# Reordering of the mixer's output projection and the hand-off into the second FFN across all four compute engines

A Trainium2 kernel in raw Bass, reviewed for correctness before it was run.

## The reference

~~~python
import math
import jax, jax.numpy as jnp
from jax import lax
import numpy as np
D_MODEL = 1024
BATCH = 1
SEQ = 512
DEPTH = 2
D_MIX = D_MODEL
D_CONV = D_MIX // 2
CONV_WIDTH = 31
CONV_PAD = CONV_WIDTH // 2
HEAD_DIM = 64
N_Q_HEADS = (D_MIX - D_CONV) // HEAD_DIM
N_KV_HEADS = 2
GQA_GROUP = N_Q_HEADS // N_KV_HEADS
D_ATTN = N_Q_HEADS * HEAD_DIM
D_KV = N_KV_HEADS * HEAD_DIM
D_IN = 2 * D_CONV + D_ATTN + 2 * D_KV
WINDOW = 128
BLOCK = 128
D_FF = 2816
EPS = 1e-6
kernel_name = "hybrid_conformer_conv_swa_alibi_macaron"
def alibi_slopes(n_heads):
    return np.asarray([2.0 ** (-8.0 * (h + 1) / n_heads) for h in range(n_heads)], dtype=np.float32)
def rmsnorm(x, g):
    xf = x.astype(jnp.float32)
    y = xf * lax.rsqrt(jnp.mean(xf * xf, axis=-1, keepdims=True) + EPS)
    return (y * g.astype(jnp.float32)).astype(x.dtype)
def layernorm(x, g, b):
    xf = x.astype(jnp.float32)
    mu = jnp.mean(xf, axis=-1, keepdims=True)
    var = jnp.mean(jnp.square(xf - mu), axis=-1, keepdims=True)
    y = (xf - mu) * lax.rsqrt(var + EPS)
    return (y * g.astype(jnp.float32) + b.astype(jnp.float32)).astype(x.dtype)
def swiglu(x, w_gate, w_up, w_down):
    return (jax.nn.silu(x @ w_gate) * (x @ w_up)) @ w_down
def conformer_conv(u, conv_w, conv_b, ln_g, ln_b):
    a, gate = jnp.split(u, 2, axis=-1)
    h = a * jax.nn.sigmoid(gate)
    h = lax.conv_general_dilated(
        h, conv_w[:, None, :].astype(h.dtype),
        window_strides=(1,), padding=[(CONV_PAD, CONV_PAD)],
        dimension_numbers=("NWC", "WIO", "NWC"),
        feature_group_count=D_CONV) + conv_b
    h = layernorm(h, ln_g, ln_b)
    return jax.nn.silu(h)
def windowed_gqa_sink(q, k, v, sink):
    B, S, _ = q.shape
    nb = S // BLOCK
    q = q.reshape(B, nb, BLOCK, N_KV_HEADS, GQA_GROUP, HEAD_DIM)
    pad = ((0, 0), (WINDOW, WINDOW), (0, 0))
    kp = jnp.pad(k, pad).reshape(B, nb + 2, BLOCK, N_KV_HEADS, HEAD_DIM)
    vp = jnp.pad(v, pad).reshape(B, nb + 2, BLOCK, N_KV_HEADS, HEAD_DIM)
    kb = jnp.concatenate([kp[:, 0:nb], kp[:, 1:nb + 1], kp[:, 2:nb + 2]], axis=2)
    vb = jnp.concatenate([vp[:, 0:nb], vp[:, 1:nb + 1], vp[:, 2:nb + 2]], axis=2)
    scale = 1.0 / math.sqrt(HEAD_DIM)
    scores = jnp.einsum("bnqkgd,bnskd->bnkgqs", q, kb).astype(jnp.float32) * scale
    dist = (jnp.arange(BLOCK)[:, None] + BLOCK) - jnp.arange(3 * BLOCK)[None, :]
    key_pos = jnp.arange(nb)[:, None] * BLOCK - BLOCK + jnp.arange(3 * BLOCK)[None, :]
    valid = (jnp.abs(dist) <= WINDOW)[None] & ((key_pos >= 0) & (key_pos < S))[:, None, :]
    slopes = jnp.asarray(alibi_slopes(N_Q_HEADS)).reshape(N_KV_HEADS, GQA_GROUP)
    bias = -slopes[:, :, None, None] * jnp.abs(dist).astype(jnp.float32)
    scores = jnp.where(valid[None, :, None, None], scores + bias[None, None], -jnp.inf)
    sink_b = sink.astype(jnp.float32).reshape(N_KV_HEADS, GQA_GROUP)[None, None, :, :, None, None]
    m = jnp.maximum(jnp.max(scores, axis=-1, keepdims=True), sink_b)
    p = jnp.exp(scores - m)
    denom = jnp.sum(p, axis=-1, keepdims=True) + jnp.exp(sink_b - m)
    o = jnp.einsum("bnkgqs,bnskd->bnqkgd", (p / denom).astype(v.dtype), vb)
    return o.reshape(B, S, D_ATTN)
def setup_inputs(seed: int = 0) -> dict:
    key = jax.random.key(seed)
    ks = jax.random.split(key, 24)
    f32 = jnp.float32
    def nrm(k, shape, scale):
        return jax.random.normal(k, shape, f32) * scale
    def gain(k, shape):
        return 1.0 + 0.02 * jax.random.normal(k, shape, f32)
    return {
        "x": jax.random.normal(ks[0], (BATCH, SEQ, D_MODEL), f32),
        "ffn1_norm": gain(ks[1], (DEPTH, D_MODEL)),
        "ffn1_w_gate": nrm(ks[2], (DEPTH, D_MODEL, D_FF), D_MODEL ** -0.5),
        "ffn1_w_up": nrm(ks[3], (DEPTH, D_MODEL, D_FF), D_MODEL ** -0.5),
        "ffn1_w_down": nrm(ks[4], (DEPTH, D_FF, D_MODEL), D_FF ** -0.5),
        "mix_norm": gain(ks[5], (DEPTH, D_MODEL)),
        "w_in": nrm(ks[6], (DEPTH, D_MODEL, D_IN), D_MODEL ** -0.5),
        "conv_w": nrm(ks[7], (DEPTH, CONV_WIDTH, D_CONV), CONV_WIDTH ** -0.5),
        "conv_b": nrm(ks[8], (DEPTH, D_CONV), 0.01),
        "conv_ln_g": gain(ks[9], (DEPTH, D_CONV)),
        "conv_ln_b": nrm(ks[10], (DEPTH, D_CONV), 0.01),
        "attn_sink": nrm(ks[11], (DEPTH, N_Q_HEADS), 0.5),
        "out_norm_conv": gain(ks[12], (DEPTH, D_CONV)),
        "out_norm_attn": gain(ks[13], (DEPTH, D_ATTN)),
        "w_out": nrm(ks[14], (DEPTH, D_MIX, D_MODEL), D_MIX ** -0.5),
        "ffn2_norm": gain(ks[15], (DEPTH, D_MODEL)),
        "ffn2_w_gate": nrm(ks[16], (DEPTH, D_MODEL, D_FF), D_MODEL ** -0.5),
        "ffn2_w_up": nrm(ks[17], (DEPTH, D_MODEL, D_FF), D_MODEL ** -0.5),
        "ffn2_w_down": nrm(ks[18], (DEPTH, D_FF, D_MODEL), D_FF ** -0.5),
        "final_norm": gain(ks[19], (D_MODEL,)),
    }
def reference(x, ffn1_norm, ffn1_w_gate, ffn1_w_up, ffn1_w_down, mix_norm, w_in,
              conv_w, conv_b, conv_ln_g, conv_ln_b, attn_sink, out_norm_conv,
              out_norm_attn, w_out, ffn2_norm, ffn2_w_gate, ffn2_w_up, ffn2_w_down,
              final_norm):
    c0 = 2 * D_CONV
    c1 = c0 + D_ATTN
    c2 = c1 + D_KV
    for l in range(DEPTH):
        x = x + 0.5 * swiglu(rmsnorm(x, ffn1_norm[l]), ffn1_w_gate[l], ffn1_w_up[l], ffn1_w_down[l])
        h = rmsnorm(x, mix_norm[l])
        u = h @ w_in[l]
        y_conv = conformer_conv(u[..., :c0], conv_w[l], conv_b[l], conv_ln_g[l], conv_ln_b[l])
        y_attn = windowed_gqa_sink(u[..., c0:c1], u[..., c1:c2], u[..., c2:], attn_sink[l])
        y = jnp.concatenate([rmsnorm(y_conv, out_norm_conv[l]),
                             rmsnorm(y_attn, out_norm_attn[l])], axis=-1)
        x = x + y @ w_out[l]
        x = x + 0.5 * swiglu(rmsnorm(x, ffn2_norm[l]), ffn2_w_gate[l], ffn2_w_up[l], ffn2_w_down[l])
    return rmsnorm(x, final_norm)
_drawn_inputs = setup_inputs
def setup_inputs(seed=0):
    import zlib
    import numpy as np
    out = dict(_drawn_inputs(seed))
    spreads = {}
    factors = {'ffn1_norm': 4.496,
     'conv_b': 3.895,
     'conv_ln_g': 12.707,
     'conv_ln_b': 27.69,
     'out_norm_conv': 18.704,
     'out_norm_attn': 16.702,
     'ffn2_norm': 7.03,
     'final_norm': 8.002}
    for name, (base, spread) in spreads.items():
        noise = np.random.default_rng([zlib.crc32(name.encode()), seed]).standard_normal(out[name].shape)
        drawn = base * np.exp(spread * noise) if base else spread * noise
        out[name] = __import__('jax').numpy.asarray(drawn.astype(out[name].dtype))
    for name, factor in factors.items():
        out[name] = (out[name] * factor).astype(out[name].dtype)
    return out
~~~

## The kernel before

This version passed the check below.

Parts that the change does not touch are left out, as marked.

~~~python
import math
from contextlib import ExitStack
import numpy as np
import concourse.bass as bass
from concourse import mybir
P = 128
D_MODEL, SEQ, DEPTH, D_FF = 1024, 512, 2, 2816
D_CONV, CONV_WIDTH, HEAD_DIM = 512, 31, 64
N_Q_HEADS, N_KV_HEADS = 8, 2
GROUP = N_Q_HEADS // N_KV_HEADS
CONV_PAD = CONV_WIDTH // 2
EPS = 1e-6
MASKED = 1e30
ND = D_MODEL // P
NF = D_FF // P
NC = D_CONV // P
NB = SEQ // P
RING = 4
LINE = 64
BANKS = 4
DOWN = (6, 6, 5, 5)
assert sum(DOWN) == NF
IN_TILES = ["g0", "a0", "g1", "a1", "g2", "a2", "g3", "a3", "k", "q0", "q1", "q2", "q3", "v"]
IN_SLOTS = [(t,) for t in range(12)] + [(12, 0), (12, 1), (13, 0), (13, 1)]
IN_BANKS = [0, 1, 4, 5]
SQUARE_BANKS = [4, 5, 6, 7]
ZERO_AHEAD, ZERO_BETWEEN = 8, 1
X_PARTS = [(0, 1), (1, 2), (2, 4), (4, 6), (6, 8)]
HALF = 4
SPARE_SQUARE, SPARE_ROOT = 3, 3
BY_POOL = 2
FFN_SLOTS, MIX_SLOTS = 2 * NF + 4 * ND, 24
LAYER_SLOTS = 2 * FFN_SLOTS + MIX_SLOTS
FFN_TURNS, MIX_TURNS = 2 * NF, 24
LAYER_TURNS = 2 * FFN_TURNS + MIX_TURNS
OUT_A_TURN, OUT_C_TURN = 16, 24
SCALED = [t for t, name in enumerate(IN_TILES) if name[0] in "gkq"]
assert LAYER_SLOTS % RING == 0 and LAYER_TURNS % BANKS == 0
STATS = ["ffn1", "mix", "mean", "var", "attn", "conv", "ffn2"]
ROOTS = ["ffn1", "mix", "var", "conv", "ffn2"]
SUMS = ["ffn1", "mix", "var", "conv", "ffn2"]
G_MIX, G_FFN2, G_NEXT = 0, 8, 16
CONV_W = 24
CONV_B = CONV_W + NC * CONV_WIDTH
LN_G, LN_B, G_CONV, G_ATTN = CONV_B + 4, CONV_B + 8, CONV_B + 12, CONV_B + 16
SINK = CONV_B + 20
N_PAR = SINK + N_Q_HEADS
ALU = mybir.AluOpType
ACT = mybir.ActivationFunctionType
# ... lines 50 to 57 left out
PROBS = 3
PT_SLOTS = 4
N_GROUPS = 2 * NB
N_UNITS = N_GROUPS * GROUP
UNITS = [(g, c) for g in range(N_GROUPS) for c in range(GROUP)]
LEAD = 3 * GROUP
SINK_AT = [0, 7, 15, 22]
DEN_IN = [0, 2, 4, 5]
RECIP_AT = [4, 13, 19, 24]
SPREAD_AT = [13, 21, 25, 31]
KEEP_AT = [14, 22, 26, 31]
EVICT_AT = [16, 22, 28, 32]
WEIGH_AT = {10: (0, 0), 11: (0, 1), 18: (1, 0), 19: (1, 1), 20: (1, 2), 26: (2, 0), 27: (2, 1), 28: (2, 2)}
# ... lines 71 to 79 left out
ATT = attention_turns()
ATT_BANK = [(6, 4, 5, 0)[k] if k < 4 else (6, 4, 5, 0)[k - 4] if k < 8 else (1, 6, 4, 5, 0)[(k - 8) % 5]
            for k in range(len(ATT))]
ATT_BANK[ATT["spread", NB - 1, 0]] = 6
TURNS = list(ATT)
ATT_BEFORE = [next((TURNS[j] for j in range(k - 1, -1, -1) if ATT_BANK[j] == ATT_BANK[k]), None)
              for k in range(len(ATT))]
V_TAPS = 21
P_TAPS = CONV_WIDTH - V_TAPS
V_ADDS = V_TAPS - 1
V_ORDER = ([(0, t) for t in range(1, 10)]
# ... lines 91 to 96 left out
V_NO = {tap: n for n, tap in enumerate(V_ORDER)}
MERGE_BEFORE = {(1, 12): 0, (2, 9): 1}
FIRST_TAP_AT = {1: 0, 3: 1, 7: 2, 10: 3}
V_SPREAD = [0, 3, 5, 6, 6, 7, 5, 6, 5, 5, 5, 5, 3, 1]
P_SPREAD = [0, 1, 3, 3, 3, 4, 4, 4, 4, 4, 4, 3, 3, 0]
ADD_SPREAD = [0, 1, 3, 3, 3, 3, 3, 3, 3, 3, 3, 2, 2, 2]
LATE_ADDS = [3, 3]
PRODUCTS = 10
LATE_TAPS = [0, 0] + [0, 1] * 5 + [1] * 8 + [3]
assert len(V_NO) == NC * V_ADDS and sum(V_SPREAD) + 2 + sum(LATE_TAPS) == NC * V_ADDS
assert sum(P_SPREAD) == sum(ADD_SPREAD) + sum(LATE_ADDS) == NC * P_TAPS
def encoder(nc, xT, first_gain, params, w_gu, w_down, w_in, w_out, out):
    with ExitStack() as ctx:
        def sb(name, shape, dt=F32, stack=ctx, align=32):
            return stack.enter_context(nc.sbuf_tensor(name, shape, dt, align_bytes=align))
        def sem(name):
            return ctx.enter_context(nc.semaphore(name))
# ... lines 114 to 170 left out
        LN_BANK = [6, 3, 6, 2]
# ... lines 172 to 178 left out
        bank = [ctx.enter_context(nc.psum_tensor(f"bank{i}", [P, SEQ], F32)) for i in range(8)]
# ... lines 180 to 290 left out
        FFNS = [(0, 0, 0, 0, "ffn1"), (FFN_SLOTS + MIX_SLOTS, FFN_TURNS + MIX_TURNS, NF, 2, "ffn2")]
        MIX_S, MIX_T = FFN_SLOTS, FFN_TURNS
# ... lines 293 to 299 left out
        V_SLOT = BANKS - 1
        block = ctx.enter_context(nc.Block())
        @block.sync
        def _(sp):
# ... lines 304 to 334 left out
            for l in range(DEPTH):
                ffn_loads(l, 0, 0)
                for s, (t, *half) in enumerate(IN_SLOTS):
                    width = 4 * P if half else 8 * P
                    start = 4 * P * half[0] if half else 0
                    src = w_in[bass.ds(l, 1), t, :, start:start + width].rearrange("o p n -> p (o n)")
                    load(l, MIX_S + s, s % RING, src, width)
                for s in range(8):
                    src = w_out[bass.ds(l, 1), s].rearrange("o p n -> p (o n)")
                    load(l, MIX_S + 16 + s, s % RING, src, 8 * P)
                ffn_loads(l, 1, FFN_SLOTS + MIX_SLOTS)
            out_v = out.rearrange("(k p) n -> p k n", p=P)
# ... lines 347 to 354 left out
        def _(pool):
# ... lines 356 to 365 left out
            nc.gpsimd.affine_select(out=dist[:], in_=dist[:], compare_op=ALU.is_ge, fill=MASKED, base=2 * P,
                                    pattern=[[-1, 3 * P]], channel_multiplier=1).then_inc(consts_p, 1)
            def low(l, n, r):
                pool.wait_ge(hi_made, slot_no(l, n) + 1)
                nc.gpsimd.tensor_tensor(w_lo[:, r, :], stage[:, r, :], w_hi[:, r, :].bitcast(F32),
# ... lines 371 to 378 left out
            def ffn_steps(l, base, next_prep, last):
                with pool.Fori(0, NF // 2) as i:
                    for j in range(4):
                        low(l, base + i * 4 + j + RING, j)
                at = base + 2 * NF
                for j in range(4):
                    low(l, at + RING + j, j)
                add_square(next_prep, 0, first=True)
                with pool.Fori(1, ND - 1) as m:
                    for j in range(4):
                        low(l, at + m * 4 + RING + j, j)
                    add_square(next_prep, m)
                if not last:
                    for j in range(4):
                        low(l, at + ND * 4 + j, j)
            pool.wait_ge(small_made, 1)
            pool.wait_ge(x_landed[3], 16)
# ... lines 396 to 401 left out
            for l in range(DEPTH):
                for j in range(0 if l else 2, RING):
                    low(l, j, j)
                ffn_steps(l, 0, prep_no(l, 1), last=False)
                def mix_low(s):
                    low(l, MIX_S + s + RING, s % RING)
                def add_products(first, count):
                    for n in range(first, first + count):
# ... lines 410 to 438 left out
                    mix_low(t)
                    add_products(done, ADD_SPREAD[t])
                    done += ADD_SPREAD[t]
                for t in (12, 13):
                    add_products(done, ADD_SPREAD[t])
                    done += ADD_SPREAD[t]
                sink_args(0)
                for g in range(N_GROUPS):
                    if g in (1, 3):
                        sink_args(g // 2 + 1)
                    if g in DEN_IN:
                        denominators(DEN_IN.index(g))
                    if g < len(LATE_ADDS):
                        add_products(done, LATE_ADDS[g])
                        done += LATE_ADDS[g]
                    if g == 1:
                        add_channel(1)
                    elif g == 4:
                        add_channel(2)
                    if g == 4:
                        sink_args(3)
                    if g >= 4:
                        mix_low(12 + g - 4)
                for s in range(4):
                    low(l, MIX_S + 16 + s + RING, s % RING)
                    for m in (2 * s, 2 * s + 1):
                        pool.wait_ge(evicted, turn_no(l, MIX_T + OUT_A_TURN + m) + 1 + BANKS)
                        nc.gpsimd.tensor_tensor(x[:, m, :], x[:, m, :], work[:, m % BANKS, :],
                                                ALU.add).then_inc(x_half, 1)
                for s in range(4):
                    for m in (2 * s, 2 * s + 1):
                        add_square(prep_no(l, 2), m, first=m == 0, of=x_square[m % 2])
                    low(l, MIX_S + 20 + s + RING, s % RING)
                ffn_steps(l, FFN_SLOTS + MIX_SLOTS, prep_no(l, 3), last=True)
            pool.wait_ge(x_weighted, BY_POOL)
            pool.wait_ge(factors_copied, 1)
            for m in range(BY_POOL):
                nc.gpsimd.tensor_tensor(result[:, m, :], work[:, m, :], std[:], ALU.mult).then_inc(result_p, 1)
        @block.scalar
        def _(act):
            def high(l, n, r, uses):
                act.wait_ge(landed[r], uses * 16 + 16)
                act.wait_ge(used, slot_no(l, n) + 1)
                nc.scalar.activation(w_hi[:, r, :], stage[:, r, :], ACT.Copy).then_inc(hi_made, 1)
            def uses_of(l, n, r):
                return l * (LAYER_SLOTS // RING) + n
            def root(l, name):
                act.wait_ge(stat_made, stat_no(l, name) + 1)
                act.wait_ge(rstd_made, root_no(l, name) + 1)
                count = D_CONV if name in ("var", "conv") else D_MODEL
                nc.scalar.activation(std[:], stat_bank[name][:], ACT.Sqrt, bias=eps[:],
                                     scale=1.0 / count).then_inc(std_made, 1)
            def token_root(l, name):
                act.wait_ge(stat_made, stat_no(l, name) + 1)
                if l:
                    act.wait_ge(token_rstd_made, l)
                count = D_CONV if name == "attn" else D_MODEL
                nc.scalar.activation(std_token[:], stat_bank[name][:, 0:NB], ACT.Sqrt, bias=eps[:],
                                     scale=1.0 / count).then_inc(token_std_made, 1)
            def high_sum(l, name):
                act.wait_ge(sq_added, (x_sum_no(l, name) + 1) * ND)
                nc.scalar.activation(sum_hi[:], sq_sum[:], ACT.Copy).then_inc(sum_high, 1)
            def high_channel_sum(ready, count):
                act.wait_ge(ready, count)
                nc.scalar.activation(sum_hi[:], channel_squares[0], ACT.Copy).then_inc(sum_high, 1)
            def square_last(prep):
                act.wait_ge(x_kept, (prep // 3 * 2 + prep % 3) * ND)
                nc.scalar.activation(side_bank[:], x[:, ND - 1, :], ACT.Square).then_inc(squared, 1)
            def ffn_steps(l, base, turns, name, last):
                if name == "ffn2" or l == 0:
                    high_sum(l, name)
                root(l, name)
                with act.Fori(0, NF // 2) as i:
                    for j in range(2):
# ... lines 513 to 530 left out
            act.wait_ge(zero_made, 1)
            nc.scalar.activation(std_token[:, 0:1], zero[:], ACT.Copy).then_inc(table_loaded, 1)
            act.wait_ge(small_made, 1)
            act.wait_ge(gain_landed, 16)
            def high_x(m):
                for i, (first, end) in enumerate(X_PARTS):
                    if m == first:
                        act.wait_ge(x_landed[i], 16)
                nc.scalar.activation(xs_hi[:, m, :], x[:, m, :], ACT.Copy,
                                     scale=gain0[:, m:m + 1]).then_inc(x_hi_made, 1)
            def high_half(j, half):
                act.wait_ge(landed[j] if half else half_landed[j], 16)
                nc.scalar.activation(w_hi[:, j, half_of(half)], stage[:, j, half_of(half)],
                                     ACT.Copy).then_inc(halves_high, 1)
            def square_x(m):
                to = square_bank(m) if m else sq_sum
# ... lines 547 to 567 left out
            for l in range(DEPTH):
# ... lines 569 to 575 left out
                def mix_high(s):
                    high(l, MIX_S + s + RING, s % RING, uses_of(l, (MIX_S + s) // RING + 1, 0))
                def tile_ready(t):
                    act.wait_ge(evicted, turn_no(l, MIX_T + t) + 1 + BANKS)
# ... lines 580 to 584 left out
                def high_qk(t, hi):
                    scaled_ready(t)
                    nc.scalar.activation(hi, in_bank(t)[:], ACT.Copy).then_inc(qk_hi, 1)
                def high_k(t):
                    scaled_ready(t)
                    for kv in range(N_KV_HEADS):
                        rows = slice(HEAD_DIM * kv, HEAD_DIM * (kv + 1))
                        nc.scalar.activation(k_hi[rows, kv, :], in_bank(t)[rows, :], ACT.Copy).then_inc(qk_hi, 1)
                def exp_scores(g, c):
                    b, kv = divmod(g, 2)
# ... lines 595 to 604 left out
                def keep_factors(b):
                    act.wait_ge(factors_spread, l * NB + b + 1)
                    if b:
                        act.wait_ge(o_evicted, l * NB + b)
                    nc.scalar.activation(token_factors[:], att_bank("spread", b, 0)[:], ACT.Copy).then_inc(factors_kept, 1)
                def products(first, count):
                    for n in range(first, first + count):
# ... lines 612 to 617 left out
                        to = y_conv[:, c, :] if t == 0 else product[add % PRODUCTS]
                        nc.scalar.activation(to, glu[:, c, V_TAPS + t:V_TAPS + t + SEQ], ACT.Copy,
                                             scale=par[:, at:at + 1]).then_inc(tap_product, 1)
                def keep_turned(g, c):
# ... lines 622 to 625 left out
                    src = att_bank("turned", g, c)[:, 0:n * P].rearrange("p (k q) -> p k q", q=P)
                    nc.scalar.activation(pt[:, g % PT_SLOTS, 0:n, c, :], src, ACT.Copy).then_inc(pt_made, 1)
                def first_tap(c):
                    tile_ready(2 * c + 1)
# ... lines 630 to 632 left out
                    nc.scalar.activation(conv_bank[c % 2][:], glu[:, c, 0:SEQ], ACT.Identity,
                                         bias=par[:, CONV_B + c:CONV_B + c + 1],
                                         scale=par[:, at:at + 1]).then_inc(first_tapped, 1)
                root(l, "mix")
                done = 0
                for t in range(12):
# ... lines 639 to 662 left out
                act.wait_ge(v_turned, l + 1)
                nc.scalar.activation(v[:], side_bank[:].rearrange("p (b d) -> p b d", d=P), ACT.Copy).then_inc(v_made, 1)
                for c in range(3):
                    exp_scores(2, c)
# ... lines 667 to 669 left out
                def high_attention(c, half):
                    at = slice(half * SEQ // 2, (half + 1) * SEQ // 2)
                    nc.scalar.activation(xs_hi[:, c, at], y_attn[:, c, at], ACT.Copy,
                                         scale=par[:, G_ATTN + c:G_ATTN + c + 1]).then_inc(y_hi_made, 1)
                for u, (g, c) in enumerate(UNITS):
# ... lines 675 to 697 left out
                for c in range(NC):
                    if c == NC - 1:
                        high_channel_sum(squares_added, (l + 1) * (NC - 1))
                    nc.scalar.activation(squares[:, c, :], y_attn[:, c, :], ACT.Square).then_inc(y_squared, 1)
                root(l, "var")
                def activate_channels(c):
                    to = bank[LN_BANK[c]][:]
                    act.wait_ge(ln_scaled, l * NC + c + 1)
                    if LN_BANK.index(LN_BANK[c]) < c:
                        act.wait_ge(y_squared, (l * 3 + 2) * NC + LN_BANK.index(LN_BANK[c]) + 1)
                    nc.scalar.activation(to, y_conv[:, c, :], ACT.Silu,
                                         bias=par[:, LN_B + c:LN_B + c + 1],
                                         scale=par[:, LN_G + c:LN_G + c + 1]).then_inc(ln_silu, 1)
                    act.wait_ge(ln_silu, l * NC + c + 1)
                    nc.scalar.activation(y_hi[:, c, :], to, ACT.Copy,
                                         scale=par[:, G_CONV + c:G_CONV + c + 1]).then_inc(y_hi_made, 1)
                def square_results(c):
                    own = bank[LN_BANK[c]][:]
                    act.wait_ge(y_split, l * 3 * NC + 2 * NC + c + 1)
                    nc.scalar.activation(own if c else channel_squares[0], own, ACT.Square).then_inc(y_squared, 1)
                token_root(l, "attn")
                mix_high(16)
                activate_channels(0)
                for c in range(1, NC):
                    activate_channels(c)
                    square_results(c - 1)
                square_results(NC - 1)
                mix_high(17)
                high_channel_sum(result_added, (l + 1) * 2 * (NC - 1))
                mix_high(18)
                root(l, "conv")
                mix_high(19)
                for m in range(ND):
                    act.wait_ge(x_made, l * ND + m + 1)
                    new_x = in_bank(m)[:]
                    nc.scalar.activation(x[:, m, :], new_x, ACT.Copy).then_inc(x_copied, 1)
                    nc.scalar.activation(xs_hi[:, m, :], new_x, ACT.Copy,
                                         scale=par[:, G_FFN2 + m:G_FFN2 + m + 1]).then_inc(x_hi_made, 1)
                    act.wait_ge(sq_added, prep_no(l, 2) * ND + max(m - 1, 0))
                    act.wait_ge(x_copied, l * ND + m + 1)
                    nc.scalar.activation(x_square[m % 2][:], x[:, m, :], ACT.Square).then_inc(squared, 1)
                    if m % 2:
                        mix_high(20 + m // 2)
                ffn_steps(l, FFN_SLOTS + MIX_SLOTS, FFN_TURNS + MIX_TURNS, "ffn2", last=True)
            summed = (DEPTH * 2 - 1) * ND
            for m in range(BY_POOL):
                act.wait_ge(x_kept, summed + m + 1)
                nc.scalar.activation(work[:, m, :], x[:, m, :], ACT.Copy,
                                     scale=par[:, G_NEXT + m:G_NEXT + m + 1]).then_inc(x_weighted, 1)
            nc.scalar.activation(std[:, 0:1], eps[:], ACT.Sqrt).then_inc(root_ready, 1)
            act.wait_ge(x_summed, summed + ND)
            act.wait_ge(sq_added, (DEPTH * 3 + 1) * ND - 1)
            nc.scalar.activation(sq[:], bank[(ND - 1) % BANKS][:], ACT.Square).then_inc(squared, 1)
            token_root(DEPTH, "ffn1")
            act.wait_ge(spread, DEPTH + 2)
            act.wait_ge(root_ready, 1)
            nc.scalar.activation(std[:], bank[0][:], ACT.Copy).then_inc(factors_copied, 1)
        @block.vector
        def _(dve):
            dve.sem_inc(evicted, BANKS)
            dve.sem_inc(rstd_made, 1)
            nc.vector.memset(zero[:], 0.0).then_inc(zero_made, 1)
            nc.vector.memset(ones[:], 1.0).then_inc(consts_v, 1)
# ... lines 761 to 778 left out
            def low_sum(l, name):
                dve.wait_ge(sum_high, sum_no(l, name) + 1)
                of = channel_squares[0] if name in ("var", "conv") else sq_sum[:]
                nc.vector.tensor_tensor(sum_lo[:], of, sum_hi[:].bitcast(F32), ALU.subtract).then_inc(sum_split, 1)
            def recip(l, name):
# ... lines 784 to 806 left out
            def ffn_steps(l, base, turns, h_base, prep, name, gain_at, last=False):
# ... lines 808 to 828 left out
                for m in range(ND):
                    new_x, no = bank[m % BANKS][:], (2 * l + h_base // NF) * ND + m + 1
                    tile_summed(l, base + 2 * NF + m * 4 + 3)
                    nc.vector.scalar_tensor_tensor(new_x, new_x, 0.5, x[:, m, :], ALU.mult,
                                                   ALU.add).then_inc(x_summed, 1)
                    dve.wait_ge(x_summed, no)
                    if last and m == ND - 1:
                        dve.wait_ge(squared, prep * ND + ND)
                    nc.vector.tensor_copy(x[:, m, :], new_x).then_inc(x_kept, 1)
                    if last:
                        if m < ND - 1:
                            dve.wait_ge(x_kept, no)
                            dve.wait_ge(sq_added, prep * ND + m)
                            nc.vector.tensor_tensor(sq[:], new_x, x[:, m, :], ALU.mult).then_inc(squared, 1)
                        continue
                    nc.vector.tensor_scalar(xs_hi[:, m, :], new_x, par[:, gain_at + m:gain_at + m + 1], None,
                                            ALU.mult).then_inc(x_hi_made, 1)
                    if m < ND - 1:
                        dve.wait_ge(x_kept, no)
                        dve.wait_ge(sq_added, prep * ND + m)
                        nc.vector.tensor_tensor(sq[:], new_x, x[:, m, :], ALU.mult).then_inc(squared, 1)
                    else:
                        dve.wait_ge(sq_added, prep * ND + m)
                        dve.wait_ge(squared, prep * ND + m + 1)
                        nc.vector.tensor_tensor(sq_sum[:], sq_sum[:], side_bank[:], ALU.add).then_inc(sq_added, 1)
                    dve.wait_ge(x_hi_made, prep * ND + m + 1)
                    nc.vector.scalar_tensor_tensor(xs_lo[:, m, :], new_x, par[:, gain_at + m:gain_at + m + 1],
                                                   xs_hi[:, m, :].bitcast(F32), ALU.mult,
                                                   ALU.subtract).then_inc(x_split, 1)
# ... lines 858 to 886 left out
            for l in range(DEPTH):
# ... lines 888 to 890 left out
                def in_summed(t):
                    tile_summed(l, MIX_S + (t if t < 12 else 13 + 2 * (t - 12)))
                def out_summed(slot, m):
                    if m % 2:
# ... lines 895 to 1064 left out
                assert done == NC * V_ADDS, done
                def out_a(m):
                    if m >= BANKS:
                        dve.wait_ge(x_half, l * ND + m - BANKS + 1)
                    out_summed(16, m)
                    nc.vector.tensor_tensor(work[:, m % BANKS, :], in_bank(m)[:], rstd[:],
                                            ALU.mult).then_inc(evicted, 1)
                def scale_channels(c):
                    dve.wait_ge(y_squared, l * 3 * NC + c + 1)
                    nc.vector.tensor_tensor(y_conv[:, c, :], y_conv[:, c, :], std[:],
                                            ALU.mult).then_inc(ln_scaled, 1)
                def add_result_squares(n, first=1, end=NC):
                    for c in range(first, end):
                        dve.wait_ge(y_squared, (l * 3 + 1 + n) * NC + c + 1)
                        if c > 1:
                            dve.wait_ge(result_added, (l * 2 + n) * (NC - 1) + c - 1)
                        to = channel_squares[0] if n else squares[:, 0, :]
                        of = bank[LN_BANK[c]][:] if n else squares[:, c, :]
                        nc.vector.tensor_tensor(to, to, of, ALU.add).then_inc(result_added, 1)
                normalise(NB - 1)
                add_channel_squares(1)
                for c in range(NC):
                    split_attention(c, 1)
                add_channel_squares(2)
                add_channel_squares(3)
                add_result_squares(0, 1, 2)
                low_sum(l, "var")
                add_result_squares(0, 2, NC)
                recip_in_place(l, "var", 0)
                token_recip(l)
                recip_in_place(l, "var", 1)
                rstd_ready(l, "var")
                scale_channels(0)
                take_rstd(l, "attn")
                def split_channels(c):
                    dve.wait_ge(y_hi_made, l * 3 * NC + 2 * NC + c + 1)
                    nc.vector.scalar_tensor_tensor(y_lo[:, c, :], bank[LN_BANK[c]][:],
                                                   par[:, G_CONV + c:G_CONV + c + 1],
                                                   y_hi[:, c, :].bitcast(F32), ALU.mult,
                                                   ALU.subtract).then_inc(y_split, 1)
                out_a(0)
                scale_channels(1)
                split_channels(0)
                out_a(1)
                scale_channels(2)
                split_channels(1)
                out_a(2)
                scale_channels(3)
                out_a(3)
                for c in range(2, NC):
                    split_channels(c)
                    out_a(2 + c)
                add_result_squares(1)
                low_sum(l, "conv")
                for half in range(2):
                    out_a(6 + half)
                    recip_in_place(l, "conv", half)
                own(l, turn(OUT_A_TURN + ND - 1))
                rstd_ready(l, "conv")
                def split_new_x(m):
                    dve.wait_ge(x_hi_made, prep_no(l, 2) * ND + m + 1)
                    nc.vector.scalar_tensor_tensor(xs_lo[:, m, :], in_bank(m)[:], par[:, G_FFN2 + m:G_FFN2 + m + 1],
                                                   xs_hi[:, m, :].bitcast(F32), ALU.mult,
                                                   ALU.subtract).then_inc(x_split, 1)
                for m in range(ND):
                    out_summed(20, m)
                    nc.vector.tensor_tensor(in_bank(m)[:], in_bank(m)[:], std[:], ALU.mult).then_inc(out_scaled, 1)
                    dve.wait_ge(x_half, l * ND + m + 1)
                    dve.wait_ge(out_scaled, l * ND + m + 1)
                    nc.vector.tensor_tensor(in_bank(m)[:], in_bank(m)[:], x[:, m, :], ALU.add).then_inc(x_made, 1)
                    if m:
                        split_new_x(m - 1)
                split_new_x(ND - 1)
                ffn_steps(l, FFN_SLOTS + MIX_SLOTS, FFN_TURNS + MIX_TURNS, NF, prep_no(l, 3), "ffn2", G_NEXT,
                          last=l == DEPTH - 1)
            token_recip(DEPTH)
            dve.wait_ge(x_kept, DEPTH * 2 * ND)
            dve.wait_ge(spread, DEPTH + 1)
            for m in range(BY_POOL, ND):
                nc.vector.scalar_tensor_tensor(result[:, m, :], x[:, m, :], par[:, G_NEXT + m:G_NEXT + m + 1],
                                               side_bank[:], ALU.mult, ALU.mult).then_inc(result_v, 1)
        @block.tensor
        def _(pe):
            pe.sem_inc(used, RING)
            def triple(to, wh, wl, mh, ml, first, last):
                nc.tensor.matmul(to, wh, mh, start=first, stop=False)
                nc.tensor.matmul(to, wh, ml, start=False, stop=False)
                return nc.tensor.matmul(to, wl, mh, start=False, stop=last)
            def weights(r, i):
                at = slice(i * P, (i + 1) * P)
                return w_hi[:, r, at], w_lo[:, r, at]
            def take(l, n):
                pe.wait_ge(split, slot_no(l, n) + 1 + RING)
            def open_bank(l, turn):
                pe.wait_ge(evicted, turn_no(l, turn) + 1)
            def statistic(name, of):
                nc.tensor.matmul(stat_bank[name][:], ones[:], of, start=True, stop=True).then_inc(stat_made, 1)
            def split_statistic(l, name):
                pe.wait_ge(sum_split, sum_no(l, name) + 1)
                every = ones_r[:]
                nc.tensor.matmul(stat_bank[name][:], every, sum_hi[:], start=True, stop=False)
                nc.tensor.matmul(stat_bank[name][:], every, sum_lo[:], start=False, stop=True).then_inc(stat_made, 1)
            def sum_tokens(to, of):
# ... lines 1168 to 1170 left out
                last.then_inc(stat_made, 1)
            def spread_factors(l, name, to=None):
                pe.wait_ge(token_rstd_made, l + 1)
                to = to or stat_bank[name]
# ... lines 1175 to 1241 left out
            def ffn_steps(l, base, turns, h_base, prep, name, next_prep):
# ... lines 1243 to 1245 left out
                for j in range(2 * int(first), 4):
                    model_tile(l, base + j, j, turns + j, j, prep if j == 0 else None,
                               between={5 if first else 4: lambda: split_statistic(l, name)} if j == 2 else None)
                with pe.Fori(1, NF // 2) as i:
                    for j in range(4):
# ... lines 1251 to 1269 left out
            for l in range(DEPTH):
                ffn_steps(l, 0, 0, 0, prep_no(l, 0), "ffn1", prep_no(l, 1))
                def in_tile(t, between=None):
                    model_tile(l, MIX_S + t, t % RING, MIX_T + t, IN_BANKS[t % BANKS], prep_no(l, 1) if t == 0 else None,
                               between=between)
                def half_tile(t, half):
                    s = 12 + 2 * (t - 12) + half
                    model_tile(l, MIX_S + s, s % RING, MIX_T + t, IN_BANKS[t % BANKS], part=(4 * half, 4 * half + 4))
                def tile_taken(t):
                    pe.wait_ge(evicted, turn_no(l, MIX_T + t) + 1 + BANKS)
# ... lines 1280 to 1342 left out
                def attention_tiles(between):
                    take(l, MIX_S + 16)
                    for half in range(2):
                        at = slice(half * SEQ // 2, (half + 1) * SEQ // 2)
# ... lines 1347 to 1356 left out
                    for m in range(2, ND):
                        if m % 2 == 0:
                            take(l, MIX_S + 16 + m // 2)
                        open_bank(l, MIX_T + OUT_A_TURN + m)
                        out_tile(16, m, xs_hi, xs_lo, 0, between)
                def channel_tiles(between):
                    for m in range(ND):
                        if m % 2 == 0:
                            take(l, MIX_S + 20 + m // 2)
                        if m >= BANKS:
                            pe.wait_ge(x_split, prep_no(l, 2) * ND + m - BANKS + 1)
# ... lines 1368 to 1373 left out
                def attention_statistic():
                    pe.wait_ge(result_added, (l * 2 + 1) * (NC - 1))
                    sum_tokens(stat_bank["attn"], squares[:, 0, :])
                in_tile(0)
                in_tile(1, {0: lambda: split_statistic(l, "mix")})
                for t in range(2, 12):
                    in_tile(t)
# ... lines 1381 to 1392 left out
                scores(2, 0)
                tile_taken(13)
                pe.wait_ge(std_made, root_no(l, "mix") + 1)
                for b in range(NB):
                    last = nc.tensor.transpose(side_bank[:, b * P:(b + 1) * P], work[:, V_SLOT, b * P:(b + 1) * P],
                                               ident[:])
                last.then_inc(v_turned, 1)
                for c in range(1, GROUP):
                    scores(2, c)
                for u, (g, c) in enumerate(UNITS):
                    turn_weights(g, c)
                    if u + LEAD < N_UNITS:
                        scores(*UNITS[u + LEAD])
                    if u == 0:
                        pe.wait_ge(v_made, l + 1)
                    if u in WEIGH_AT:
                        weigh_values(*WEIGH_AT[u])
                    if u in SPREAD_AT:
                        spread_denominators(SPREAD_AT.index(u))
                    if u == 28:
                        channel_mean()
                for i in range(keys_of(NB - 1)[1]):
                    weigh_values(NB - 1, i)
                attention_tiles({(2, 0): lambda: split_statistic(l, "var"), (2, 2): attention_statistic,
                                 (3, 0): lambda: spread_factors(l, "attn"), (7, 3): lambda: split_statistic(l, "conv")})
                channel_tiles({})
                pe.wait_ge(x_split, prep_no(l, 2) * ND + ND - 2)
                ffn_steps(l, FFN_SLOTS + MIX_SLOTS, FFN_TURNS + MIX_TURNS, NF, prep_no(l, 2), "ffn2", prep_no(l, 3))
            for of in (sq_sum, sq):
                if of is sq_sum:
                    pe.wait_ge(sq_added, (DEPTH * 3 + 1) * ND - 1)
                else:
                    add_spare(SPARE_SQUARE)
                    pe.wait_ge(squared, (DEPTH * 3 + 1) * ND)
                for b in range(NB):
                    last = nc.tensor.matmul(side_bank[:, b:b + 1], of[:, b * P:(b + 1) * P], ones[:, 0:1],
                                            start=of is sq_sum and b == 0, stop=of is sq and b == NB - 1)
            last.then_inc(stat_made, 1)
            add_spare(SPARE_ROOT)
            spread_factors(DEPTH, "ffn1")
            spread_factors(DEPTH, "ffn1", bank[0])
def by_partition(v):
    return v.reshape(v.shape[0], -1, P).transpose(0, 2, 1)
def tiles_of(w, n_out):
    *lead, k, n = w.shape
    w = w.reshape(*lead, k // P, P, n // n_out, n_out)
    d = len(lead)
    w = w.transpose(*range(d), d + 2, d + 1, d, d + 3)
    return w.reshape(*lead, n // n_out, P, k // P * n_out)
def heads_paired(v, axis):
# ... lines 1443 to 1445 left out
def kernel(**inputs):
# ... lines 1447 to 1466 left out
    w_out = a["w_out"]
    out_a = tiles_of(heads_paired(w_out[:, D_CONV:], 1), P)
    out_c = tiles_of(w_out[:, :D_CONV], P)
    pair = [t.reshape(DEPTH, ND // 2, 2, P, 4 * P).transpose(0, 1, 3, 2, 4).reshape(DEPTH, ND // 2, P, 8 * P)
            for t in (out_a, out_c)]
    arrays = {
        "xT": a["x"].reshape(SEQ, D_MODEL).T,
# ... lines 1474 to 1482 left out
    args = [nc.dram_tensor(k, v.shape, mybir.dt.from_np(v.dtype), kind="ExternalInput").ap()
            for k, v in arrays.items()]
    out = nc.dram_tensor("out", (D_MODEL, SEQ), F32, kind="ExternalOutput").ap()
# ... lines 1486 to 1489 left out
~~~

## The change

The change shortens the critical path from the mixer's output projection into the second FFN. The convolution branch's sum of squares moves from the last attention tile into the first channel tile, so the tensor engine waits for it later. The scalar engine takes the convolution root before its weight splits, and it produces `xs_hi` before copying the new residual back to `x`. The vector and Pool engines evict earlier, and the vector engine slots the `xs_lo` split between the two steps that form the next residual tile.

~~~diff
--- before.py
+++ after.py
@@ -459,13 +459,16 @@
                         sink_args(3)
                     if g >= 4:
                         mix_low(12 + g - 4)
                 for s in range(4):
-                    low(l, MIX_S + 16 + s + RING, s % RING)
+                    if s != 1:
+                        low(l, MIX_S + 16 + s + RING, s % RING)
                     for m in (2 * s, 2 * s + 1):
                         pool.wait_ge(evicted, turn_no(l, MIX_T + OUT_A_TURN + m) + 1 + BANKS)
                         nc.gpsimd.tensor_tensor(x[:, m, :], x[:, m, :], work[:, m % BANKS, :],
                                                 ALU.add).then_inc(x_half, 1)
+                    if s == 1:
+                        low(l, MIX_S + 16 + s + RING, s % RING)
                 for s in range(4):
                     for m in (2 * s, 2 * s + 1):
                         add_square(prep_no(l, 2), m, first=m == 0, of=x_square[m % 2])
                     low(l, MIX_S + 20 + s + RING, s % RING)
@@ -723,17 +726,17 @@
                     square_results(c - 1)
                 square_results(NC - 1)
                 mix_high(17)
                 high_channel_sum(result_added, (l + 1) * 2 * (NC - 1))
+                root(l, "conv")
                 mix_high(18)
-                root(l, "conv")
                 mix_high(19)
                 for m in range(ND):
                     act.wait_ge(x_made, l * ND + m + 1)
                     new_x = in_bank(m)[:]
-                    nc.scalar.activation(x[:, m, :], new_x, ACT.Copy).then_inc(x_copied, 1)
                     nc.scalar.activation(xs_hi[:, m, :], new_x, ACT.Copy,
                                          scale=par[:, G_FFN2 + m:G_FFN2 + m + 1]).then_inc(x_hi_made, 1)
+                    nc.scalar.activation(x[:, m, :], new_x, ACT.Copy).then_inc(x_copied, 1)
                     act.wait_ge(sq_added, prep_no(l, 2) * ND + max(m - 1, 0))
                     act.wait_ge(x_copied, l * ND + m + 1)
                     nc.scalar.activation(x_square[m % 2][:], x[:, m, :], ACT.Square).then_inc(squared, 1)
                     if m % 2:
@@ -1093,17 +1096,17 @@
                 recip_in_place(l, "var", 0)
                 token_recip(l)
                 recip_in_place(l, "var", 1)
                 rstd_ready(l, "var")
-                scale_channels(0)
                 take_rstd(l, "attn")
                 def split_channels(c):
                     dve.wait_ge(y_hi_made, l * 3 * NC + 2 * NC + c + 1)
                     nc.vector.scalar_tensor_tensor(y_lo[:, c, :], bank[LN_BANK[c]][:],
                                                    par[:, G_CONV + c:G_CONV + c + 1],
                                                    y_hi[:, c, :].bitcast(F32), ALU.mult,
                                                    ALU.subtract).then_inc(y_split, 1)
                 out_a(0)
+                scale_channels(0)
                 scale_channels(1)
                 split_channels(0)
                 out_a(1)
                 scale_channels(2)
@@ -1115,10 +1118,11 @@
                     split_channels(c)
                     out_a(2 + c)
                 add_result_squares(1)
                 low_sum(l, "conv")
+                out_a(6)
+                out_a(7)
                 for half in range(2):
-                    out_a(6 + half)
                     recip_in_place(l, "conv", half)
                 own(l, turn(OUT_A_TURN + ND - 1))
                 rstd_ready(l, "conv")
                 def split_new_x(m):
@@ -1128,13 +1132,13 @@
                                                    ALU.subtract).then_inc(x_split, 1)
                 for m in range(ND):
                     out_summed(20, m)
                     nc.vector.tensor_tensor(in_bank(m)[:], in_bank(m)[:], std[:], ALU.mult).then_inc(out_scaled, 1)
+                    if m:
+                        split_new_x(m - 1)
                     dve.wait_ge(x_half, l * ND + m + 1)
                     dve.wait_ge(out_scaled, l * ND + m + 1)
                     nc.vector.tensor_tensor(in_bank(m)[:], in_bank(m)[:], x[:, m, :], ALU.add).then_inc(x_made, 1)
-                    if m:
-                        split_new_x(m - 1)
                 split_new_x(ND - 1)
                 ffn_steps(l, FFN_SLOTS + MIX_SLOTS, FFN_TURNS + MIX_TURNS, NF, prep_no(l, 3), "ffn2", G_NEXT,
                           last=l == DEPTH - 1)
             token_recip(DEPTH)
@@ -1413,10 +1417,10 @@
                         channel_mean()
                 for i in range(keys_of(NB - 1)[1]):
                     weigh_values(NB - 1, i)
                 attention_tiles({(2, 0): lambda: split_statistic(l, "var"), (2, 2): attention_statistic,
-                                 (3, 0): lambda: spread_factors(l, "attn"), (7, 3): lambda: split_statistic(l, "conv")})
-                channel_tiles({})
+                                 (3, 0): lambda: spread_factors(l, "attn")})
+                channel_tiles({(0, 2): lambda: split_statistic(l, "conv")})
                 pe.wait_ge(x_split, prep_no(l, 2) * ND + ND - 2)
                 ffn_steps(l, FFN_SLOTS + MIX_SLOTS, FFN_TURNS + MIX_TURNS, NF, prep_no(l, 2), "ffn2", prep_no(l, 3))
             for of in (sq_sum, sq):
                 if of is sq_sum:
~~~

## The check

The check is the build for the chip, then a run in the instruction-level simulator with its race detector on. The run must end, and the outputs must be finite and agree with the reference within bounds. The ways it can end:

A. it passes
B. a data race: two accesses to the same memory (SBUF, PSUM or DRAM) that nothing orders, a PSUM bank conflict among them
C. a semaphore race: a wait that different increments can meet, or an increment or clear that is not ordered with a wait and can change what the wait sees
D. deadlock or hang: instructions wait on each other for ever, whether the build finds the cycle, the simulator stops, or the run times out
E. NaN or inf turns up in an output or on the way
F. wrong values: finite, but they differ from the reference by more than the check allows
G. a read of memory that was never written or still holds another tile's data, or an access out of bounds
H. the build refuses the kernel: no space, an operand or instruction that the hardware rules do not allow, or a check of the builder such as low-precision accumulation
I. the chip stops the program with an error

## The review, before the run

**Deadlock, moved convolution statistic.** ACT now runs `root(l, "conv")` before `mix_high(18)`. The root needs PE to reach channel tile 0.
- That tile takes slot MIX_S+20. Its high part is `mix_high(16)`, already issued, and its low part is Pool's `s == 0` step.
- Attention tiles 0 to 7 use slots 16 to 19, prepared earlier by `mix_high(12..15)` and `mix_low(12..15)`.
- Even if channel tile 0 needed every attention eviction, `out_a(6)` and `out_a(7)` now precede `recip_in_place(l, "conv", ...)`.

No cycle.

**Deadlock, Pool.** `out_a(6)` and `out_a(7)` wait for `x_half` of m=2 and m=3. Pool now does those adds before `low` of slot 21. `low(22)` waits for `mix_high(18)`, which follows the root, and only the adds for m=4..7 lie behind it. DVE needs those in the channel loop, after the root. Safe. The order of slots 20, 21, 22, 23 in `hi_made` and `split` is unchanged.

**`scale_channels(0)` after `out_a(0)`.** `take_rstd` depends on PE's spread at (3, 0) and on `token_recip`, both ahead of it. `std` is not overwritten before `root(l, "conv")`, whose statistic depends on all scaled channels. Safe.

**`y_hi`, `y_lo` in channel tile 0.** The statistic at (7, 3) used to order all splits before the channel tiles. `split_channels(0..2)` precede `out_a(4)`, whose eviction should open tile 0's bank. The statistic at (0, 2) waits on `sum_split`, issued after `split_channels(3)`. Plausibly safe, though the opening wait is in omitted lines.

**PSUM banks of the new residual.** This is the place that deserves the least trust. `in_bank(m)` cycles over banks 0, 1, 4, 5, so tiles m and m+4 share a bank. Its readers are:
- ACT's `nc.scalar.activation(x[:, m, :], new_x, ACT.Copy)`;
- ACT's `xs_hi` activation;
- DVE's `split_new_x(m)`.

DVE waits only on `dve.wait_ge(x_hi_made, prep_no(l, 2) * ND + m + 1)`. PE reuses the bank on `pe.wait_ge(x_split, prep_no(l, 2) * ND + m - BANKS + 1)`.

Before, the copy to `x` preceded `xs_hi` on ACT. `x_hi_made` therefore stood for both ACT reads, and through `x_split` it released the bank to PE. After the swap, `x_hi_made` fires before the copy.

Take layer 0, m=0, bank 0:
- ACT finishes `xs_hi[:, 0]`, increments `x_hi_made`, and starts the copy out of bank 0.
- DVE, in iteration 1, is released by that increment and runs `split_new_x(0)`, also reading bank 0. Nothing orders the two. The Trainium skill's PSUM page says ScalarE and VectorE reading one bank and quadrant together is a collision, reads against reads included.
- `x_split` then lets PE start channel tile 4 with `start=True` into bank 0. No visible wait has seen `x_copied` of m=0, so ACT's read and PE's overwrite are unordered too.

`x_copied` is awaited in the visible code only by ACT itself before its Square. `x_hi_made` of m=1 would cover the copy of m=0, but tile 4 waits only for the first split. Tiles 5, 6 and 7 repeat the pattern in banks 1, 4 and 5.

The kernel elsewhere guards this hazard. The last FFN tile makes DVE wait on `squared` before copying a bank that ACT reads. The final factors are spread into two banks, one for each engine.

A hidden `x_copied` wait in `channel_tiles` would close only the PE half. It was not needed before, so it is unlikely.

**Into FFN2.** The wait for ND-2 splits implies `x_hi_made` of m=5, hence the copy of m=4, so bank 0 is free. Bank 1 is probably covered because FFN tile 0 consumes every split first.

**Numerics, shapes, initialisation.** The arithmetic and operands are unchanged. By likely timing ACT's copy ends before PE's overwrite, so wrong values are less likely than a detector report.

Chances: A 12%, B 79%, C 2%, D 4%, E 0.5%, F 1.5%, G 0.5%, H 0.3%, I 0.2%.

Forecast: B

## The result

The version failed with a data race.

~~~text
PsumBankConflict: PSUM bank conflict (core 0): DVE READ(bank0) and the earlier Activation READ(bank0) both use PSUM bank 0, partitions 0-31, and nothing orders them: the earlier instruction is Activation instruction #312 and engine DVE is only synchronized with Activation instructions through #311. Two engines may not access one 2048-byte PSUM bank within the same 32-partition quadrant at the same time, reads included and whether or not their bytes overlap (here partitions 0-127 on Activation and 0-127 on DVE): the bank is one single-ported RAM per partition and the hardware does not arbitrate. On trn2 the NEFF runs to completion and NRT reports TRAINIUM_NC_ERROR_TYPE_PSUM_COLLISION (NRT_EXEC_COMPLETED_WITH_ERR, code 1004), a colliding read can return corrupted data and a colliding Activation or DVE write is mostly dropped; measured for every pairing of a PE write, an Activation read or write and a DVE read or write in one block, clean across quadrants and across banks. Order the two with a semaphore wait, or put them on different banks. (neuron-cc's scheduler fences such pairs, in a pass concourse does not run; Tile serializes the accesses to each PSUM bank.)
Prior Instruction I-1875 : ACT Activation out=[dt.float32@x_set:[[4096, 128], [1, 512]]] in=[dt.float32@bank0_set:[[512, 128], [1, 512]], 0, 1, 0] func=ActivationFunctionType.Copy  update:S[x_copied]++1
Current Instruction I-3447 : DVE TensorScalarPtr wait:S[x_hi_made]>=17 out=[dt.float32r@xs_lo_set:[[4096, 128], [1, 512]]] in=[dt.float32@bank0_set:[[512, 128], [1, 512]], dt.float32@par_set+8:[[176, 128], [1, 1]], dt.float32@xs_hi_set:[[4096, 128], [1, 512]]] op0=AluOpType.mult reverse0=False op1=AluOpType.subtract reverse1=False apply_transpose=False is_tensor_scalar_addr=False is_scalar_tensor_tensor=True is_tensor_tensor_scan=False negate_second_output=False  update:S[x_split]++1
Prior Instruction Traceback:
  File 
~~~

## The repair

A later version passed the same check. Against the failing version:

~~~diff
--- before.py
+++ after.py
@@ -727,21 +727,21 @@
                 square_results(NC - 1)
                 mix_high(17)
                 high_channel_sum(result_added, (l + 1) * 2 * (NC - 1))
                 root(l, "conv")
                 mix_high(18)
                 mix_high(19)
                 for m in range(ND):
                     act.wait_ge(x_made, l * ND + m + 1)
                     new_x = in_bank(m)[:]
+                    nc.scalar.activation(x[:, m, :], new_x, ACT.Copy).then_inc(x_copied, 1)
                     nc.scalar.activation(xs_hi[:, m, :], new_x, ACT.Copy,
                                          scale=par[:, G_FFN2 + m:G_FFN2 + m + 1]).then_inc(x_hi_made, 1)
-                    nc.scalar.activation(x[:, m, :], new_x, ACT.Copy).then_inc(x_copied, 1)
                     act.wait_ge(sq_added, prep_no(l, 2) * ND + max(m - 1, 0))
                     act.wait_ge(x_copied, l * ND + m + 1)
                     nc.scalar.activation(x_square[m % 2][:], x[:, m, :], ACT.Square).then_inc(squared, 1)
                     if m % 2:
                         mix_high(20 + m // 2)
                 ffn_steps(l, FFN_SLOTS + MIX_SLOTS, FFN_TURNS + MIX_TURNS, "ffn2", last=True)
             summed = (DEPTH * 2 - 1) * ND
             for m in range(BY_POOL):
                 act.wait_ge(x_kept, summed + m + 1)
@@ -1127,23 +1127,23 @@
                 rstd_ready(l, "conv")
                 def split_new_x(m):
                     dve.wait_ge(x_hi_made, prep_no(l, 2) * ND + m + 1)
                     nc.vector.scalar_tensor_tensor(xs_lo[:, m, :], in_bank(m)[:], par[:, G_FFN2 + m:G_FFN2 + m + 1],
                                                    xs_hi[:, m, :].bitcast(F32), ALU.mult,
                                                    ALU.subtract).then_inc(x_split, 1)
                 for m in range(ND):
                     out_summed(20, m)
                     nc.vector.tensor_tensor(in_bank(m)[:], in_bank(m)[:], std[:], ALU.mult).then_inc(out_scaled, 1)
-                    if m:
-                        split_new_x(m - 1)
                     dve.wait_ge(x_half, l * ND + m + 1)
                     dve.wait_ge(out_scaled, l * ND + m + 1)
                     nc.vector.tensor_tensor(in_bank(m)[:], in_bank(m)[:], x[:, m, :], ALU.add).then_inc(x_made, 1)
+                    if m:
+                        split_new_x(m - 1)
                 split_new_x(ND - 1)
                 ffn_steps(l, FFN_SLOTS + MIX_SLOTS, FFN_TURNS + MIX_TURNS, NF, prep_no(l, 3), "ffn2", G_NEXT,
                           last=l == DEPTH - 1)
             token_recip(DEPTH)
             dve.wait_ge(x_kept, DEPTH * 2 * ND)
             dve.wait_ge(spread, DEPTH + 1)
             for m in range(BY_POOL, ND):
                 nc.vector.scalar_tensor_tensor(result[:, m, :], x[:, m, :], par[:, G_NEXT + m:G_NEXT + m + 1],
                                                side_bank[:], ALU.mult, ALU.mult).then_inc(result_v, 1)
~~~

## Which parts matter

Each of these was run through the same check:

- only the part of the repair at lines 736 to 738 (from `nc.scalar.activation(xs_hi[:, m, :], new_x, ACT.Copy,`) of the failing version: passed the check
- only the part of the repair at lines 1136 to 1137 (from `if m:`) of the failing version: deadlocked ("DeadlockException: Deadlock detected! / simulate(): machine quiescent with 43 timeline(s) still parked — deadlock: /   core 0 I-10045: parked on SemWait { wait: SyncWait { sync_type: semaphore, id: 119, ant_name: Some("split"), wait_mode: sem_ge_reg, wait_value: None, wait_reg: Some("SP_tmp_224") }, receive_overhead_ns: 0 }")
- only the part of the repair at lines 1141 to 1141 (from `split_new_x(ND - 1)`) of the failing version: failed with a data race, as before

## Why

The fault is the new order of two ACT instructions in the mixer's last loop, together with what `x_hi_made` then stands for. Both read the same PSUM tile, `new_x = in_bank(m)[:]`. After the change the `xs_hi` activation comes first and increments `x_hi_made`. The copy `nc.scalar.activation(x[:, m, :], new_x, ACT.Copy).then_inc(x_copied, 1)` comes second.

DVE's `split_new_x(m)` also reads `in_bank(m)`. Its only wait is `dve.wait_ge(x_hi_made, prep_no(l, 2) * ND + m + 1)`. In the version before, the copy preceded the `xs_hi` activation on ACT, so this one count covered both ACT reads. After the swap it covers only the first. In the visible code nothing on DVE waits for `x_copied`; ACT alone does, before its Square.

The tool's message fits this account.
- The DVE instruction waits for `S[x_hi_made]>=17`. With `ND` = 8 and m from 0 to 7, 17 = 2·8 + 0 + 1 is the only solution, so `prep_no` is 2 and m is 0.
- The operand `par_set+8` agrees, because `G_FFN2` is 8.
- `IN_BANKS[0]` is 0, which gives bank 0.
- The earlier instruction updates `x_copied`, so it is the copy, ACT #312.
- DVE is synchronised through #311, which matches the `xs_hi` activation directly before it.

The order of events is short. ACT finishes `xs_hi` for m = 0 and raises `x_hi_made` to 17. ACT then reads bank 0 again for the copy. DVE, in trip m = 1 of its loop, is released and reads bank 0 for `split_new_x(0)`. Nothing orders those two reads.

The runs of parts decide what matters. Restoring the copy ahead of `xs_hi` (lines 736 to 738) passes on its own. That is a cure and not a silencing: `x_hi_made` again comes after both ACT reads, so it really orders them before DVE's read. The cost is that `xs_hi` is again issued behind the copy.

Moving `split_new_x(m - 1)` back behind the `x_made` add is not needed for the cure. The passing run kept the early split. Moving only the split back, both halves together, was not run; its wait would still be on `x_hi_made` alone, so the race should remain.

The two halves of that move, taken singly, are incomplete edits.
- Adding the late call while keeping the early one races as before.
- Deleting the early call leaves one `split_new_x` call per layer, after the loop. In code order, PE's channel tile m = 4 waits for `x_split` at `prep_no(l, 2) * ND + 1`. DVE reaches its first split only after trips m = 4 to 7, whose `out_summed` presumably needs those tiles. PE and DVE then wait for each other. The printed SP wait on `split` would be downstream of that. This is read from the code; the printed message shows one of 43 parked timelines.

The rest of the change is present in the passing run: the earlier convolution root, Pool's later `low`, the `out_a` and `scale_channels` moves, and the statistic in channel tile (0, 2). None of it fails the check.

Another fix, keeping the new ACT order and adding `dve.wait_ge(x_copied, l * ND + m + 1)` in `split_new_x`, was not run.

The evidence does not settle whether PE's reuse of the bank, released through `x_split`, was a second race in the failing version. The tool reported only the DVE read. The wait that opens the bank may also involve omitted lines.

## On a chip

It can do harm on a chip if the two reads overlap: the Trainium skill's PSUM page says a ScalarE read and a VectorE read of one bank and quadrant collide, the run ends with status 1004, and colliding reads mostly get wrong data. The code puts ACT's copy directly behind the increment that releases DVE, so an overlap is plausible, but no chip run is shown.

## The review in hindsight

The review named the cause and chose the right letter. The deciding step was to ask what a semaphore stood for before and after the swap: "After the swap, `x_hi_made` fires before the copy." Before that it had listed the readers of the finished tile in `in_bank(m)` and quoted DVE's only wait; after it, it worked out layer 0, m = 0, bank 0. That is the tile and the bank in the tool's message. It also counted reads against reads as a conflict, without which two readers of one tile would look harmless.

It closed the deadlock suspicions about the moved root and Pool's `low` by counting slots, and the passing run with those lines bears it out.

Its second claim, that PE's overwrite of the bank is unordered too, follows from the visible waits but was never reported or tested. The remark that ACT's copy likely ends before PE's overwrite is a judgement of timing, which the run does not test; the review used it for the small chance given to F.

## What to carry to other kernels

When two instructions of one engine change places, list every semaphore they carry and ask what each waiter relied on besides the instruction that increments it. On an engine that completes its instructions in order, as ScalarE does here, a count raised by the last of several reads covers the earlier ones too; the same count on the first does not cover the later ones. DMAs give no such cover in general, since a later one that runs on fewer DMA engines may complete before an earlier one. In PSUM, two engines that only read one bank and quadrant still need an order, so look for the wait even where no data dependency exists.
